# A change to a kernel

A Trainium2 kernel in raw Bass. Each change is traced through the code before it is run; then its result is given, and at the end why.

## The inputs

From the reference program:

~~~python
D_MODEL = 1024
BATCH = 1
SEQ = 512
DEPTH = 1
MIX_WIDTH = D_MODEL
SB_WIDTH = D_MODEL // 2
SB_HEADS = 8
SB_HEAD_DIM = SB_WIDTH // SB_HEADS
POOL_WIDTH = MIX_WIDTH - SB_WIDTH
POOL_WINDOWS = (2, 4, 8, 16)
POOL_GROUPS = len(POOL_WINDOWS)
POOL_GROUP_DIM = POOL_WIDTH // POOL_GROUPS
IN_WIDTH = 3 * SB_WIDTH + POOL_WIDTH
D_FF = -(-8 * D_MODEL // (3 * 256)) * 256
Q_BLOCK = 128
N_MOD = 6
EPS = 1e-6
CHUNK = 64
SSD_EXPAND = 2
SSD_INNER = SSD_EXPAND * D_MODEL
SSD_HEAD_DIM = 64
SSD_HEADS = SSD_INNER // SSD_HEAD_DIM
SSD_GROUPS = 4
SSD_HPG = SSD_HEADS // SSD_GROUPS
SSD_STATE = 128
SSD_CONV = 4
SSD_XBC = SSD_INNER + 2 * SSD_GROUPS * SSD_STATE
SCONV_DIM = D_MODEL
SCONV_K = 3
FFN_HIDDEN = ((8 * D_MODEL + 767) // 768) * 256
IN_SIZES = (SSD_INNER, SSD_XBC, SSD_HEADS, SCONV_DIM, SCONV_DIM, SCONV_DIM, D_MODEL, D_MODEL)
IN_DIM = sum(IN_SIZES)
IN_SPLITS = tuple(int(v) for v in np.cumsum(IN_SIZES)[:-1])
_drawn_inputs = setup_inputs
def setup_inputs(seed=0):
    out = dict(first_inputs(seed))
    for name, value in second_inputs(seed + 1).items():
        if name != "x":
            out[name + "_2"] = value
    return out
def setup_inputs(seed=0):
    import zlib
    import numpy as np
    out = dict(_drawn_inputs(seed))
    spreads = {}
    factors = {'b_cond': 2.863, 'ssd_conv_b_2': 8.0, 'ssd_norm_w_2': 2.842, 'norm_ffn_w_2': 2.799}
    for name, (base, spread) in spreads.items():
        noise = np.random.default_rng([zlib.crc32(name.encode()), seed]).standard_normal(out[name].shape)
        drawn = base * np.exp(spread * noise) if base else spread * noise
        out[name] = __import__('jax').numpy.asarray(drawn.astype(out[name].dtype))
    for name, factor in factors.items():
        out[name] = (out[name] * factor).astype(out[name].dtype)
    return out
~~~

## The kernel

This version passes the check below. Parts that the changes do not touch are left out, as marked.

~~~python
from contextlib import ExitStack
import concourse.bass as bass
from concourse import mybir
F32 = mybir.dt.float32
F32R = mybir.dt.float32r
ALU = mybir.AluOpType
ACT = mybir.ActivationFunctionType
P = 128
T = 512
D = 1024
KT = D // P
FT = 2816 // P
NCH = T // P
EPS = 1e-6
RING = 4
R0 = 4
LEAD = 3
HEADS = 8
# ... lines 19 to 26 left out
QKVU = ["q0", "k0", "v0", "q1", "k1", "v1", "u0", "q2", "k2", "v2", "u1", "q3", "k3", "v3", "u2", "u3"]
EARLY = 4
BETWEEN = [("v1",), ("u0",), ("q2", "k2"), ("v2", "u1"), ("q3", "k3"), ("v3",), ("u2",), ("u3",)]
def nth(kind, p):
# ... lines 31 to 38 stand in the diff
U_GU2, U_DN2, U_END = 212, 256, 288
STEPS = 2 * KT
BESIDE = {0: ("sc", 2), 1: ("sc", 3), 2: ("sc", 4), 3: ("bc", 1), 4: ("sc", 5), 5: ("sc", 6), 6: ("sc", 7), 7: ("bc", 2),
          8: ("pj", 0), 9: ("pj", 1), 10: ("pj", 2), 11: ("bc", 3), 12: ("pj", 3), 13: ("pj", 4), 14: ("pj", 5), 15: ("pj", 6)}
PARTS_OF = {"sc": ("c", "x", "b"), "bc": ("B", "C"), "pj": ("gb", "pj")}
def beside(kind, m):
    return [(part, m) for part in PARTS_OF[kind]]
def mixer_units():
    order = beside("bc", 0) + beside("sc", 0) + beside("sc", 1)
# ... lines 48 to 65 left out
HL_WO = KT + JOINTS * (KT - len(POOL_L))
# ... lines 67 to 86 left out
C, NC = {}, 0
for _n, _k in _CONS:
    C[_n] = NC
    NC += _k
def hybrid_blocks(nc, w8, w22, wcond, wdt, wpool, vecs, cons, atts, sels, xin, out):
# ... lines 92 to 94 left out
    def sem(name):
        return ctx.enter_context(nc.semaphore(name))
    with ctx:
        con = sb("con", [P, NC])
# ... lines 99 to 104 left out
        acum_rows = nc.dram_tensor("acum_rows", (32, T), F32, kind="Internal").ap()
        raw = sb("raw", [P, RING, 1024])
        whi = sb("whi", [P, RING, 1024], F32R)
        wlo = sb("wlo", [P, RING, 1024], F32R)
# ... lines 109 to 116 left out
        gffn = sb("gffn", [P, KT])
        halves = sb("halves", [P, 32])
        def region(build):
            with ExitStack() as s:
                return build(lambda name, shape, dt=F32, stack=s: sb(name, shape, dt, stack))
        def phase_a(a):
# ... lines 123 to 127 left out
            t.update(h1l=a("h1l", [P, KT, T], F32R), mixh=a("mixh", [P, KT, T], F32R),
                     mixl=a("mixl", [P, KT, T], F32R), cond=a("cond", [P, RING, 1024]), macc=a("macc", [P, 2, 1024]),
# ... lines 130 to 133 left out
            t.update(qh=a("qh", [P, 2, T], F32R), kh=a("kh", [P, 2, T], F32R), vT=a("vT", [P, T]), vtok=a("vtok", [P, 2, NCH, P]),
                     pw=a("pw", [P, NZ]),
                     padA=a("padA", [P, 16 + T]), padB=a("padB", [P, 16 + T]), padC=a("padC", [P, 16 + T]),
                     pooled=a("pooled", [P, T]), wp=a("wp", [P, 4, P]))
# ... lines 138 to 153 left out
        mix2, h2h, h2l, fh1, fl1, hth, sqx, sg1, ff1, wdtr = region(phase_f)
# ... lines 155 to 166 left out
        def phase_e(a):
# ... lines 168 to 186 left out
                     cbm=a("cbm", [P, NCH, P]))
            t.update(btok=a("btok", [P, NCH, P]), atg=a("atg", [32, T]),
                     xr=a("xr", [P, 2, 3 + T]), cx=a("cx", [P, 2, T]), th=a("th", [P, T]), xs=a("xs", [P, 2, T]),
# ... lines 190 to 200 stand in the diff
        raw_in = [sem(f"raw_in{j}") for j in range(RING)]
        cond_in = [sem(f"cond_in{j}") for j in range(RING)]
        s_vec, s_con, s_att, s_wp, s_wdt, s_out, out_ready = map(
            sem, ("s_vec", "s_con", "s_att", "s_wp", "s_wdt", "s_out", "out_ready"))
        s_x = [sem(f"s_x{e}") for e in range(2)]
        s_keep, s_back, wd_zero, dtt_ready, dtr_done = map(sem, ("s_keep", "s_back", "wd_zero", "dtt_ready", "dtr_done"))
# ... lines 207 to 214 stand in the diff
        ht_ready, hs_ready, hh_ready, hl_ready, hl_pool, upd_ready, res_ready = map(
            sem, ("ht_ready", "hs_ready", "hh_ready", "hl_ready", "hl_pool", "upd_ready", "res_ready"))
        qkvu_ready, vtr_done, vtok_ready = map(sem, ("qkvu_ready", "vtr_done", "vtok_ready"))
        qkl_ready = sem("qkl_ready")
        late_ready, z_done, az_ready, e_ready, l_ready, sp_ready, sph_ready, spl_ready = map(
            sem, ("late_ready", "z_done", "az_ready", "e_ready", "l_ready", "sp_ready", "sph_ready", "spl_ready"))
        mask_done, cum_done, w_ready, pv_done, mixh_ready, mixl_ready = map(
            sem, ("mask_done", "cum_done", "w_ready", "pv_done", "mixh_ready", "mixl_ready"))
        pad_zero, pstep, pooled_ready, pooly_done, poolh_ready, pooll_ready = map(
            sem, ("pad_zero", "pstep", "pooled_ready", "pooly_done", "poolh_ready", "pooll_ready"))
        gs_ready, us_ready = map(sem, ("gs_ready", "us_ready"))
        mix_ready, sg_ready, ff_ready, fh_ready, fl_ready = map(
            sem, ("mix_ready", "sg_ready", "ff_ready", "fh_ready", "fl_ready"))
        c_ready, pr_ready, cstep, cv_ready, vh_ready, vl_ready, sgb_ready, mrg_ready = map(
            sem, ("c_ready", "pr_ready", "cstep", "cv_ready", "vh_ready", "vl_ready", "sgb_ready", "mrg_ready"))
        xr_ready, tap, conv_ready, bc_ready, dt_done, dt_v, dt_a, acum_done, atok_ready = map(
            sem, ("xr_ready", "tap", "conv_ready", "bc_ready", "dt_done", "dt_v", "dt_a", "acum_done", "atok_ready"))
# ... lines 232 to 245 left out
        def con_(name, lo=0, n=P, rows=P):
            return con[0:rows, C[name] + lo:C[name] + lo + n]
# ... lines 248 to 278 left out
        def _(sp):
# ... lines 280 to 308 left out
            sp.dma_start(con[:, :], cons[:, :]).then_inc(s_con, 16)
            def load_in(u):
                kind, p = QKVU[u]
                load_unit(u, u % RING, w8_at(4 * int(p) + "qkvu".index(kind)))
# ... lines 313 to 315 left out
                load_scale(0, i)
            load_in(0)
            load_in(1)
# ... lines 319 to 327 stand in the diff
            for u in range(RING, 2 * RING):
                load_in(u)
            for j in range(RING):
                load_cond(16 + j)
            for h in range(HEADS - 1):
# ... lines 333 to 342 left out
            sp.dma_start(wdtr[:, :, :], wdt[:, :, :]).then_inc(s_wdt, 16)
            down(U_DN1, 0)
            def load_rows(s):
# ... lines 346 to 348 left out
                rows = acum_rows[2 * s:2 * s + 2, :].unsqueeze(0).broadcast_to([P, 2, T])
# ... lines 350 to 411 left out
        def _(pe):
            def banks(taken, nb=4):
                n = len(taken)
                def wait(i, j):
                    it, pos = (i, j - nb) if j >= nb else (i - 1, j - nb + n)
                    s, base = taken[pos]
                    each = sum(r[0] is s for r in taken)
# ... lines 419 to 424 left out
            def unit(u, j, oh, ol, k0, n, bank, first=True, last=True, each=None, order=None, late=False):
                pe.wait_ge(hi_ready, u + 1)
                for i, k in enumerate(order or range(n - late)):
                    if each is not None:
                        pe.wait_ge(*each(k))
                    w = slice(k * P, (k + 1) * P)
                    pe.matmul(bank, whi[:, j, w], oh[:, k0 + k, :], start=first and i == 0, stop=False)
                    pe.matmul(bank, whi[:, j, w], ol[:, k0 + k, :], start=False, stop=False)
                pe.wait_ge(lo_ready, u + 1)
                for i, k in enumerate(order or range(n - late)):
                    mm = pe.matmul(bank, wlo[:, j, k * P:(k + 1) * P], oh[:, k0 + k, :], start=False,
                                   stop=last and i == n - 1)
                if late:
                    pe.wait_ge(*each(n - 1))
                    mm = strip(j, oh, ol, k0, n - 1, bank, slice(0, T), False, last)
                mm.then_inc(unit_used, 1)
# ... lines 441 to 462 left out
            def mod_sum(m):
                pe.wait_ge(cond_used, KT * m + KT)
                if m == 2:
                    pe.wait_ge(mod_ready, 3)
                for k in range(KT):
                    mm = pe.matmul(PR[:, 3, KT * m + k:KT * m + k + 1], macc[:, m % 2, k * P:(k + 1) * P],
                                   con_("ones", 0, 1), start=True, stop=True)
                mm.then_inc(msum_done, 1)
            def mod_part(m, ks, used):
                pe.wait_ge(cond_used, used)
                for k in ks:
                    mm = pe.matmul(PR[:, 3, KT * m + k:KT * m + k + 1], macc[:, m, k * P:(k + 1) * P], con_("ones", 0, 1),
                                   start=False, stop=True, skip_group_check=True)
                mm.then_inc(msum_done, 1)
            def early(u, part, other, k, start=False, stop=False):
                return pe.matmul(in_bank(u), part[:, u, k * P:(k + 1) * P], other[:, k, :], start=start, stop=stop)
            def early_pair(ks, between=None):
                for u in range(2):
                    pe.wait_ge(hi_ready, u + 1)
                    for k in ks:
                        if u == 0:
                            pe.wait_ge(*xa_high(k))
                        early(u, whi, mixh, k, start=k == 0)
                pe.wait_ge(lo_ready, 1)
                for k in ks:
                    early(0, wlo, mixh, k)
                for k in ks:
                    pe.wait_ge(xa_low, k + 1)
                    early(1, whi, mixl, k)
                    early(0, whi, mixl, k, stop=k == KT - 1)
                if between is not None:
                    between()
# ... lines 495 to 523 stand in the diff
            pe.wait_ge(s_con, 16)
# ... lines 525 to 535 stand in the diff
                elif u < EARLY + 3:
                    pe.wait_ge(qkl_ready, 2)
                else:
                    pe.wait_ge(qkvu_ready, u - 1)
# ... lines 540 to 543 left out
                else:
                    unit(u, u % RING, h1h, h1l, 0, KT, in_bank(u))
            def first_whole(u):
# ... lines 547 to 553 stand in the diff
                for k in range(KT):
                    pe.matmul(in_bank(u), wlo[:, u % RING, k * P:(k + 1) * P], h1h[:, k, :], start=False, stop=False)
                for k in range(KT):
# ... lines 557 to 559 left out
                mm.then_inc(unit_used, 1)
            def v_turn(p):
                pe.wait_ge(qkvu_ready, EARLY if p == 0 else nth("v", p) + 1)
                if p >= 1:
                    pe.wait_ge(vtok_ready, p)
                if p >= 2:
                    pe.wait_ge(pooll_ready, p - 1)
# ... lines 567 to 605 left out
            def pool_map(g):
# ... lines 607 to 612 left out
                pe.matmul(PR[:, 2, :], wp[:, g, :], pooled[:, :], start=True, stop=True).then_inc(pooly_done, 1)
# ... lines 614 to 616 left out
            for h in range(HEADS):
# ... lines 618 to 627 left out
                    pool_map(h // 2 - 1)
                if h in (2, 4, 6):
                    mod_sum(1 + h // 2)
# ... lines 631 to 647 stand in the diff
                    pe.wait_ge(mix_ready, R0 + 4 * e + j + 1)
                    if e == 0:
                        pe.wait_ge(lo_ready, u + 1)
# ... lines 651 to 656 left out
                    mm.then_inc(half_done if e == 0 else unit_used, 1)
# ... lines 658 to 680 left out
            def gate_up(first, first_u, hh, hl, ready, gate_taken, up_taken):
                wait = banks([gate_taken, up_taken] * 2)
                with pe.Fori(first, FT // 2) as i:
                    for j in range(4):
                        wait(i, j)
                        unit(4 * i + (first_u + j), j, hh, hl, 0, KT, PR[:, j, :],
                             each=ready if j == 0 else None)
# ... lines 688 to 705 left out
            for e, c in enumerate(HALF):
                for j, (k0, nk) in enumerate(DOWN_K):
# ... lines 708 to 713 left out
                    if e == 1:
                        mm.then_inc(unit_used, 1)
# ... lines 716 to 719 left out
            def mixed(name, oh=None, ol=None, k0=0, each=None):
# ... lines 721 to 726 left out
                unit(u, u % RING, h3h if oh is None else oh, h3l if ol is None else ol, k0, KT, bank(name),
                     first=kind != "A1", last=kind != "A0", each=each)
            def first_units():
                pe.wait_ge(dt_v, 1)
# ... lines 731 to 739 stand in the diff
                            if e == 0 and k == 0:
                                pe.wait_ge(lo_ready, U_SC + j + 1)
                            mm = strip(j, h3h, h3l, 0, k, PR[:, j, :], c, k == 0, k == KT - 1)
                            if e == 1 and k == KT - 1:
                                mm.then_inc(unit_used, 1)
                    if e == 0:
                        x_sum(3)
                        pe.wait_ge(lo_ready, U_SC + 4)
                    for k in range(KT):
                        mm = strip(3, h3h, h3l, 0, k, PR[:, 3, :], c, k == 0, k == KT - 1)
# ... lines 750 to 758 stand in the diff
                for n, m in enumerate(("upto", "after", "ones")):
                    mm = pe.matmul(AX[:, 1, n * P:(n + 1) * P], con_(m), da[:, :, :].rearrange("p c h -> p (c h)"),
                                   start=True, stop=True)
                mm.then_inc(acum_done, 1)
                for c in range(NCH):
                    mm = pe.matmul(AX[0:32, 0, c * P:(c + 1) * P], da[:, c, :], con_("upto"), start=True, stop=True,
                                   skip_group_check=True)
# ... lines 766 to 870 left out
            for j in range(4):
                wait(0, j)
                unit(U_GU2 + j, j, h4h, h4l, 0, KT, PR[:, j, :],
                     each=(lambda k: (hl_ready, HL_WO + k + 1)) if j == 0 else None, late=j == 0)
# ... lines 875 to 906 left out
        def _(act):
            def hi(i, per, c):
                j = c % RING
                if not isinstance(i, int) or per * i + c >= RING:
                    act.wait_ge(unit_used, per * i + (c - RING + 1))
                act.wait_ge(raw_in[j], (per // RING * 16) * i + 16 * (c // RING + 1))
                act.activation(whi[:, j, :], raw[:, j, :], ACT.Copy).then_inc(hi_ready, 1)
# ... lines 914 to 934 left out
            def x_squares(q, ks):
                for k in ks:
                    if k == 0 and q >= 1:
                        act.wait_ge(sqx_done, q)
                    act.wait_ge(res_ready, KT * q + k + 1)
                    act.activation(sqx[:, k, :], x[:, k, HALF[q % 2]], ACT.Square).then_inc(sqx_ready, 1)
            def split_half(q, hh, ks, shift=None):
                for k in ks:
                    act.wait_ge(ht_ready, KT + KT * q + k + 1)
                    h, dst = hth[:, k % RING, :], hh[:, k, HALF[q % 2]]
                    if shift is None:
                        ins = act.activation(dst, h, ACT.Copy)
                    elif k in POOL_L:
                        act.activation(h, h, ACT.Identity, bias=shift(k)).then_inc(hs_ready, 1)
                        act.wait_ge(hs_ready, len(POOL_L) * q + POOL_L.index(k) + 1)
                        ins = act.activation(dst, h, ACT.Copy)
                    else:
                        ins = act.activation(dst, h, ACT.Identity, bias=shift(k))
                    ins.then_inc(hh_ready, 1)
            def h1_high(k):
                act.wait_ge(xa_full, k + 1)
                act.activation(h1h[:, k, :], xn[:, k, :], ACT.Identity, bias=mod[:, k:k + 1]).then_inc(h1_ready, 1)
            for s in (mix_ready, sg_ready):
                act.sem_inc(s, R0)
            act.sem_inc(hh_ready, KT)
# ... lines 960 to 969 left out
            hi(0, 4, 0)
            xa(2)
            hi(0, 4, 1)
            for k in range(4):
                xa_whole(k)
            hi(0, 4, 2)
            act.wait_ge(mod_ready, 2)
            for k in range(4, KT):
                xa(k)
            for k in range(4, KT):
                xa_whole(k)
# ... lines 981 to 991 stand in the diff
                if kind == 0:
                    if p >= 2:
                        act.wait_ge(z_done, 4 * p - 4)
                    ins = act.activation(qh[:, p % 2, :], PR[:, u % 2, :], ACT.Copy, scale=0.125)
# ... lines 996 to 1007 left out
                ins.then_inc(qkvu_ready, 1)
# ... lines 1009 to 1014 left out
            def soft(h):
# ... lines 1016 to 1025 left out
                for n, (c, w, _) in enumerate(PARTS):
# ... lines 1027 to 1029 left out
                    act.activation(sph[:, c:c + w], sp_[:, c:c + w], ACT.Copy).then_inc(sph_ready, 1)
# ... lines 1031 to 1039 left out
            def pool_high(g):
                act.wait_ge(pooly_done, g + 1)
                act.activation(mixh[:, 4 + g, :], PR[:, 2, :], ACT.Copy, scale=vec_("pool_scale", g)).then_inc(
                    poolh_ready, 1)
# ... lines 1044 to 1054 stand in the diff
            act.activation(late[:, :, :], att[:, :, :], ACT.Copy).then_inc(late_ready, 1)
            hi(0, 4, 6)
            in_step(4)
            for h in range(HEADS):
# ... lines 1059 to 1076 left out
            def keep(slot, v, bank, dst, c):
                act.wait_ge(vacc, v)
                act.activation(sq[:, slot, 0:c.stop - c.start], bank[:, c], ACT.Square).then_inc(msq_ready, 1)
                act.activation(dst[:, c], bank[:, c], ACT.Copy).then_inc(mix_ready, 1)
            def out_piece(n):
                m, c = PIECES_OUT[n]
                act.wait_ge(*((half_done, n - 3) if 4 <= n < KT else (unit_used, U_OUT + m + 1)))
                keep(n % 2, V_OUT + max(n - 1, 0), PR[:, m % 4, :], mix1[:, m, :], c)
            def shift1(k):
# ... lines 1086 to 1090 left out
            for n in range(4, KT):
                out_piece(n)
            mix_rms(0)
            out_piece(8)
            hi(0, 4, U_GU1)
# ... lines 1096 to 1107 stand in the diff
            mix_rms(1)
            split_half(0, h2h, (4, 5, 6, 7), shift1)
            x_squares(1, range(KT))
            x_rms(1)
            split_half(1, h2h, range(KT), shift1)
            def feed_forward(n, first_u, sg, ff, fh):
                def pair(i, early=False):
                    for b in range(2):
                        hi(i, 4, first_u + 2 * b + LEAD + (early and b == 0))
                        if n == 1:
                            act.wait_ge(unit_used, 4 * i + (first_u + 2 * b + 1))
# ... lines 1119 to 1125 left out
                        act.activation(tile(fh, 2 * i + b), ff[:, b, :], ACT.Copy).then_inc(fh_ready, 1)
                if n == 1:
                    pair(0, early=True)
# ... lines 1129 to 1137 stand in the diff
                act.wait_ge(*((half_done, 5) if n == KT - 1 else (unit_used, U_DN1 + 4 * m + 4)))
                keep(n % 2, V_DN1 + n - 1, PR[:, (0, 1, 2)[n - 6], :], mix2[:, m, :], c)
            with act.Fori(0, KT // 2 - 1) as i:
                for b in range(2):
                    for j in range(4):
                        hi(i, 8, U_DN1 + 4 * b + j + LEAD)
                    act.wait_ge(unit_used, 8 * i + (U_DN1 + 4 * b + 4))
# ... lines 1145 to 1149 left out
            down_piece(7)
            mix_rms(2)
            hi(0, 4, U_SC)
            x_squares(2, (0, 1))
# ... lines 1154 to 1162 stand in the diff
            hi(0, 4, U_SC + 3)
            split_half(2, h3h, range(3, KT))
            x_squares(3, range(KT))
            x_rms(3)
            split_half(3, h3h, range(KT))
            def ahead(name):
                if AT[name] >= U_SC + 4:
                    hi(0, 4, AT[name] + LEAD)
                act.wait_ge(unit_used, AT[name] + 1)
            def taken(name):
# ... lines 1173 to 1176 left out
                act.activation(xr[:, n % 2, 3:], bank(name), ACT.Copy).then_inc(xr_ready, 1)
# ... lines 1178 to 1182 left out
            def part(name):
# ... lines 1184 to 1189 left out
                if kind == "c":
                    if m >= 2:
                        act.wait_ge(pr_ready, m - 1)
                    act.activation(cb[:, m % 2, :], bank(name), ACT.Copy).then_inc(c_ready, 1)
                elif kind == "b":
                    act.wait_ge(cv_ready, m + 1)
                    act.activation(vh[:, m, :], cv[:, m % 2, :], ACT.Copy).then_inc(vh_ready, 1)
                elif kind == "gb":
                    if m >= 2:
                        act.wait_ge(mrg_ready, m - 1)
                    act.activation(sgb[:, m % 2, :], bank(name), ACT.Sigmoid).then_inc(sgb_ready, 1)
            def v_square(s):
                act.wait_ge(yv_ready, s + 1)
                act.wait_ge(vacc, V_SSD - 1 + s)
# ... lines 1204 to 1210 stand in the diff
            hi(0, 4, U_SC + 5)
            part(("c", 0))
            hi(0, 4, U_SC + 6)
# ... lines 1214 to 1216 left out
            act.activation(ea[:, :], vec[:, V["a_log"]:V["a_log"] + 32], ACT.Exp).then_inc(dt_a, 1)
            act.preload_act_table_set("natural_log_exp_and_others")
            act.wait_ge(dt_v, 4)
            act.activation(dte[:, :, :], dte[:, :, :], ACT.Exp).then_inc(dt_a, 1)
            act.wait_ge(dt_a, 3)
            act.activation(dte[:, :, :], dte[:, :, :], ACT.Ln, bias=1.0).then_inc(dt_a, 1)
# ... lines 1223 to 1321 left out
        def _(dve):
# ... lines 1323 to 1325 left out
            def half_h(q, scale, shift, hh, hl, beside=lambda k: None):
# ... lines 1327 to 1348 left out
            def half_x(q, mix, gate, beside=lambda k: None):
                c = HALF[q % 2]
                dve.wait_ge(r_ready, 2 * q + 2)
                def residual(k):
                    dve.wait_ge(upd_ready, KT * q + k + 1)
                    dve.tensor_tensor(x[:, k, c], x[:, k, c], step_half(q, k), ALU.add).then_inc(res_ready, 1)
                for k in range(KT):
                    if k >= 2:
                        dve.wait_ge(res_ready, KT * q + k - 1)
                    dve.scalar_tensor_tensor(step_half(q, k), mix[:, k, c], gate[:, k:k + 1], r_half(q), ALU.mult,
                                             ALU.mult).then_inc(upd_ready, 1)
                    if k > 0:
                        residual(k - 1)
                    beside(k)
                residual(KT - 1)
            def mod_unit(at):
                j, (m, k) = at % RING, divmod(at, KT) if at >= 2 * KT else (0, at - KT)
                dve.wait_ge(cond_in[j], 16 * (at // RING + 1))
                if k == 0:
                    if m >= 2:
                        dve.wait_ge(msum_done, max(m, 3))
                    ins = dve.tensor_scalar(macc[:, m % 2, :], cond[:, j, :], cvec[:, k:k + 1], None, ALU.mult)
                else:
                    dve.wait_ge(cond_used, at)
                    ins = dve.scalar_tensor_tensor(macc[:, m % 2, :], cond[:, j, :], cvec[:, k:k + 1],
                                                   macc[:, m % 2, :], ALU.mult, ALU.add)
                ins.then_inc(cond_used, 1)
            def mod_scale(e, i):
# ... lines 1377 to 1381 left out
                for a in range(2):
                    part, k = cond[:, j, 512 * a:512 * a + 512], 2 * i + a
# ... lines 1384 to 1390 left out
            def scale(e):
                c = slice(4 * e, 4 * e + 4)
                dve.wait_ge(msum_done, e + 1)
                dve.scalar_tensor_tensor(amix[:, c], PR[:, 3, KT + 4 * e:KT + 4 * e + 4], 1.0, cols("g_mix_pre", 4 * e, 4),
                                         ALU.add, ALU.mult).then_inc(mod_ready, 1)
            def norm_x(k):
                dve.tensor_tensor(xn[:, k, :], x[:, k, :], AX[:, 1, :], ALU.mult).then_inc(ht_ready, 1)
# ... lines 1398 to 1404 left out
            def h1_lower(k):
                dve.wait_ge(h1_ready, k + 1)
                dve.scalar_tensor_tensor(h1l[:, k, :], xn[:, k, :], mod[:, k:k + 1], h1h[:, k, :], ALU.add,
                                         ALU.subtract).then_inc(hl_ready, 1)
            for s in (gs_ready, us_ready, ff_ready):
                dve.sem_inc(s, R0)
# ... lines 1411 to 1422 left out
            xa(3)
            for k in range(4):
                xa_lower(k)
# ... lines 1426 to 1434 stand in the diff
                xa_lower(k)
            for n in range(1, KT):
                mod_unit(KT + n)
            dve.wait_ge(msum_done, 3)
            dve.tensor_scalar(mod[:, 0:KT], PR[:, 3, 0:KT], 1.0, None, ALU.mult).then_inc(mod_ready, 1)
# ... lines 1440 to 1467 stand in the diff
            def mask(h):
                for n, (_, _, blocks) in enumerate(PARTS):
# ... lines 1470 to 1491 left out
            def pooling(g):
                dve.wait_ge(qkvu_ready, nth("u", g) + 1)
                src = padA
                for s in range(g + 1):
                    dst, w = (padB, padC)[s % 2], 1 << s
                    pool_step(dve.tensor_tensor(dst[:, 16:], src[:, 16:], src[:, 16 - w:16 - w + T], ALU.add))
                    dve.wait_ge(pstep, counts["pool"])
                    src = dst
                if g >= 1:
                    dve.wait_ge(pooly_done, g)
                pool_step(dve.scalar_tensor_tensor(pooled[:, :], src[:, 16:], 1.0 / (2 << g), padA[:, 16:], ALU.mult,
                                                   ALU.subtract))
                pool_step(dve.tensor_tensor(pfix[:, :], src[:, 16:32], con_("inv", 16 * g, 16), ALU.mult))
                dve.wait_ge(pstep, counts["pool"])
                dve.tensor_tensor(pooled[:, 0:16], pfix[:, :], padA[:, 16:32], ALU.subtract).then_inc(pooled_ready, 1)
# ... lines 1507 to 1510 left out
            def pair_low(p):
                dve.wait_ge(mixh_ready, p + 1)
                dve.tensor_tensor(mixl[:, p, :], AX[:, 3, :], mixh[:, p, :], ALU.subtract).then_inc(mixl_ready, 1)
            def qk_low(kind, p):
                u = nth(kind, p)
                dve.wait_ge(qkvu_ready, u + 1)
# ... lines 1517 to 1519 left out
                dve.scalar_tensor_tensor(dst[:, p % 2, :], in_bank(u), 0.125 if kind == "q" else 1.0, src[:, p % 2, :],
                                         ALU.mult, ALU.subtract).then_inc(qkl_ready, 1)
            for h in range(HEADS):
# ... lines 1523 to 1525 left out
                if h in (2, 4, 6):
                    pair_low(h // 2 - 1)
                if h == 7:
# ... lines 1529 to 1544 stand in the diff
                dve.wait_ge(msq_ready, per * i + (first + c + 1))
                dve.wait_ge(vacc, per * i + (v0 + c))
                dve.tensor_tensor(ssum[:, :], ssum[:, :], sq[:, slot, :], ALU.add).then_inc(vacc, 1)
# ... lines 1548 to 1552 left out
            def out_piece(n):
                add_piece(PIECES_OUT, n, 0, V_OUT)
# ... lines 1555 to 1561 left out
            dve.tensor_tensor(gffn[:, :], mod[:, 40:48], cols("g_ffn_post"), ALU.mult).then_inc(mod_ready, 1)
            for n in range(4, KT):
                out_piece(n)
# ... lines 1565 to 1572 stand in the diff
                done = FT * (n - 1)
                with dve.Fori(0, FT // 2) as i:
                    for b in range(2):
                        if n == 1:
                            dve.wait_ge(sg_ready, 2 * i + (R0 + done + b + 1))
                            dve.wait_ge(unit_used, 4 * i + (first_u + 2 * b + 2))
                            dve.tensor_tensor(ff[:, b, :], sg[:, b, :], PR[:, 2 * b + 1, :], ALU.mult).then_inc(ff_ready, 1)
                        else:
                            dve.wait_ge(unit_used, 4 * i + (first_u + 2 * b + 1))
# ... lines 1582 to 1584 left out
                            dve.wait_ge(unit_used, 4 * i + (first_u + 2 * b + 2))
# ... lines 1586 to 1588 left out
                            dve.tensor_tensor(ff[:, b, :], ff[:, b, :], sg[:, b, :], ALU.mult).then_inc(ff_ready, 1)
                        dve.wait_ge(fh_ready, 2 * i + (done + b + 1))
                        dve.tensor_tensor(tile(fl, 2 * i + b), ff[:, b, :], tile(fh, 2 * i + b), ALU.subtract).then_inc(
# ... lines 1592 to 1602 stand in the diff
            with dve.Fori(0, KT // 2 - 1) as i:
                for b in range(2):
                    accumulate(i, 2, b, b, N_OUT, V_DN1)
# ... lines 1606 to 1612 stand in the diff
            dve.memset(pr[:, :, 0:2], 0.0).then_inc(pad_zero, 1)
            dve.wait_ge(dt_done, 1)
            dve.memset(xr[:, :, 0:3], 0.0).then_inc(pad_zero, 1)
            dve.wait_ge(pad_zero, 5)
            def conv4(name):
# ... lines 1618 to 1621 left out
                if n >= 2 and CONVS[n - 2][0] != "xs":
                    dve.wait_ge(bc_ready, sum(c[0] != "xs" for c in CONVS[:n - 1]))
                dve.tensor_scalar(cx[:, n % 2, :], xr[:, n % 2, 0:T], vec_("conv_w", chan), vec_("conv_b", chan), ALU.mult,
                                  ALU.add).then_inc(tap, 1)
                for k in (1, 2, 3):
                    dve.wait_ge(tap, 3 * n + k)
                    dve.scalar_tensor_tensor(cx[:, n % 2, :], xr[:, n % 2, k:k + T], vec_("conv_w", chan + 24 * k),
                                             cx[:, n % 2, :], ALU.mult, ALU.add).then_inc(tap if k < 3 else conv_ready, 1)
            def part(name):
# ... lines 1631 to 1713 left out
                dve.scalar_tensor_tensor(xs[:, s % 2, :], th[:, :], 1.0, cx[:, CONVS.index(("xs", s)) % 2, :], ALU.add,
                                         ALU.mult).then_inc(xs_ready, 1)
# ... lines 1716 to 1811 left out
def kernel(**inputs):
# ... lines 1813 to 1822 left out
    z, xs, b_, c_ = (tiles(w2[:, s:s + n]) for s, n in ((0, 2048), (2048, 2048), (4096, 512), (4608, 512)))
# ... lines 1824 to 1868 left out
~~~

## The check

Each version is built for the chip and then run in the instruction-level simulator with its race detector on. The run must end, and the outputs must be finite and agree with the reference within bounds. A version can fail by a data race, a semaphore race, a deadlock, NaN or inf, wrong values, a read of memory that it has not written, or a refusal by the build. The simulator fills memory that was never written with NaN and refuses most reads of bytes that still belong to an earlier tile.

## Change 1, to the kernel above

~~~diff
--- before.py
+++ after.py
@@ -31,8 +31,8 @@
     return QKVU.index(f"{kind}{p}")
 def lows(u):
     return sum(name[0] in "qk" for name in QKVU[:u + 1])
-OUT_K = (0, 1, 2, 4, 5, 6, 7, 3)
-SUMS_OUT = {(1, 7): (0, 1), (2, 2): (2,), (2, 5): (3,), (2, 7): (4,), (3, 0): (5,), (3, 1): (6,), (3, 2): (7,)}
+OUT_K = (0, 1, 2, 4, 5, 6, 3, 7)
+SUMS_OUT = {(1, 7): (0, 1), (2, 2): (2,), (2, 4): (3,), (2, 5): (4,), (2, 6): (5,), (2, 7): (6,), (3, 0): (7,)}
 SUMS_GU1 = {6: (0,), 7: (1, 2)}
 U_IN, U_OUT, U_GU1, U_DN1 = 0, 16, 24, 68
 U_SC, U_WO = 100, 204
@@ -190,11 +190,11 @@
                      xdt=a("xdt", [P, NCH, P]), xde=a("xde", [P, 3, P]), seg=a("seg", [P, 2, NCH, P]),
                      st=a("st", [P, 3, P]))
             with ExitStack() as s:
-                t.update(wdth=a("wdth", [P, 32 * KT + 96], F32R, s), wdtl=a("wdtl", [P, 32 * KT + 96], F32R, s))
+                t.update(wdt2=a("wdt2", [P, 64 * KT + 64], F32R, s), twice=a("twice", [P, 32], F32, s))
             t.update(eab=a("eab", [P, T]), yb=a("yb", [P, T]), gz=a("gz", [P, T]), abc_b=a("abc_b", [P, 2, T]))
             return t.values()
         (x_re, h3h, h3l, yh, vh, vl, cb, pr, cv, yl, yy, mh, ml, sga, ta, sgb, dt, dte, da, dta, ea, atok, toend, dec, cbm,
-         btok, atg, xr, cx, th, xs, xdt, xde, seg, st, wdth, wdtl, eab, yb, gz, abc_b) = region(phase_e)
+         btok, atg, xr, cx, th, xs, xdt, xde, seg, st, wdt2, twice, eab, yb, gz, abc_b) = region(phase_e)
         PR = ctx.enter_context(nc.psum_tensor("PR", [P, 4, T], F32))
         AX = ctx.enter_context(nc.psum_tensor("AX", [P, 4, T], F32))
         AXf = AX[:, :, :].rearrange("p a b -> p (a b)")
@@ -207,8 +207,9 @@
         hi_ready, lo_ready, unit_used, cond_used = map(sem, ("hi_ready", "lo_ready", "unit_used", "cond_used"))
         cvec_ready, mod_ready, msum_done, shift_ready, bias_ready, scale_step = map(
             sem, ("cvec_ready", "mod_ready", "msum_done", "shift_ready", "bias_ready", "scale_step"))
+        bias_step = sem("bias_step")
         xa_scalar, xa_vector, xa_low, xa_full, h1_ready = map(sem, ("xa_scalar", "xa_vector", "xa_low", "xa_full", "h1_ready"))
-        bias_rows, rows_taken, bias_done, q_whole = map(sem, ("bias_rows", "rows_taken", "bias_done", "q_whole"))
+        rows_taken, bias_done, q_whole = map(sem, ("rows_taken", "bias_done", "q_whole"))
         sq_ready, sq_used, ss_ready, ln_ready, r_ready = map(sem, ("sq_ready", "sq_used", "ss_ready", "ln_ready", "r_ready"))
         msq_ready, vacc = map(sem, ("msq_ready", "vacc"))
         half_done, sqx_ready, sqx_done = map(sem, ("half_done", "sqx_ready", "sqx_done"))
@@ -319,9 +320,8 @@
             for i in range(4):
                 load_scale(1, i)
             load_in(2)
+            load_in(3)
             for n in range(KT):
-                if n == 4:
-                    load_in(3)
                 load_cond(KT + n, n)
             sp.dma_start(att[:, :, :], atts[:, :, :]).then_inc(s_att, 16)
             sp.dma_start(wp[:, :, :], wpool[:, :, :]).then_inc(s_wp, 16)
@@ -495,29 +495,28 @@
                 pe.wait_ge(lo_ready, 2)
                 for k in ks:
                     early(1, wlo, mixh, k, stop=k == KT - 1)
-            def early_unit(u, between=None):
+            def early_unit(u, ks, between=None):
                 pe.wait_ge(hi_ready, u + 1)
-                for k in range(KT):
+                for k in ks:
                     early(u, whi, mixh, k, start=k == 0)
                     early(u, whi, mixl, k)
                 if between is not None:
                     between()
                 pe.wait_ge(lo_ready, u + 1)
+                for k in ks:
+                    early(u, wlo, mixh, k, stop=k == KT - 1)
+            def shift_rows(u):
+                pe.wait_ge(shift_ready, 2)
                 for k in range(KT):
-                    early(u, wlo, mixh, k, stop=k == KT - 1)
-            def shift_rows():
-                pe.wait_ge(shift_ready, 2)
-                for u in (0, 2):
-                    for k in range(KT):
-                        for part in (whi, wlo):
-                            mm = pe.matmul(AX[0:2, 3, u * P:(u + 2) * P], shifts[:, k, :], part[:, u:u + 2, k * P:(k + 1) * P],
-                                           start=k == 0 and part is whi, stop=k == KT - 1 and part is wlo,
-                                           skip_group_check=True)
-                    mm.then_inc(unit_used, 2)
-            def shift_columns():
-                pe.wait_ge(rows_taken, 1)
-                for u in range(EARLY):
-                    mm = pe.matmul(AX[:, 0, u:u + 1], pooled[0:2, u * P:(u + 1) * P], con_("ones", 0, 1, rows=2), start=True,
+                    for part in (whi, wlo):
+                        mm = pe.matmul(AX[0:2, 3 - u // 2 * 2, 0:2 * P], shifts[:, k, :], part[:, u:u + 2, k * P:(k + 1) * P],
+                                       start=k == 0 and part is whi, stop=k == KT - 1 and part is wlo,
+                                       skip_group_check=True)
+                mm.then_inc(unit_used, 2)
+            def shift_columns(u):
+                pe.wait_ge(rows_taken, u // 2 + 1)
+                for n in (u, u + 1):
+                    mm = pe.matmul(AX[:, 0, n:n + 1], pooled[0:2, n * P:(n + 1) * P], con_("ones", 0, 1, rows=2), start=True,
                                    stop=True, skip_group_check=True)
                 mm.then_inc(bias_done, 1)
             pe.wait_ge(s_vec, 16)
@@ -525,11 +524,15 @@
             pe.matmul(PR[:, 3, 0:16], con_("ident"), vec[:, V["b_cond"]:V["b_cond"] + 16], start=True, stop=True)
             sumsq(range(KT))
             mod_part(1, range(4), 4)
-            early_pair(range(4), between=lambda: mod_part(1, range(4, KT), 8))
+            early_pair(range(4))
+            early_unit(2, range(4))
+            early_unit(3, range(4), between=lambda: mod_part(1, range(4, KT), 8))
             early_pair(range(4, KT))
-            early_unit(2)
-            early_unit(3, between=lambda: mod_part(0, range(KT), 16))
-            shift_rows()
+            early_unit(2, range(4, KT))
+            early_unit(3, range(4, KT), between=lambda: mod_part(0, range(KT), 16))
+            shift_rows(0)
+            shift_rows(2)
+            shift_columns(0)
             def in_unit(u):
                 if u == EARLY:
                     pe.wait_ge(mod_ready, 3)
@@ -547,7 +550,7 @@
                 pe.wait_ge(hi_ready, u + 1)
                 for k in range(KT):
                     if k == 4:
-                        shift_columns()
+                        shift_columns(2)
                     pe.wait_ge(h1_ready, k + 1)
                     pe.matmul(in_bank(u), whi[:, u % RING, k * P:(k + 1) * P], h1h[:, k, :], start=k == 0, stop=False)
                 pe.wait_ge(lo_ready, u + 1)
@@ -631,17 +634,29 @@
                 values(h)
                 if h == 6:
                     pool_map(2)
-            mod_sum(5)
             pool_map(3)
-            for m in range(4):
-                if m == 0:
-                    pe.wait_ge(qkvu_ready, 16)
+            def out_first():
+                pe.wait_ge(qkvu_ready, 16)
+                pe.wait_ge(hi_ready, U_OUT + 1)
+                for i, k in enumerate(OUT_K):
+                    pe.wait_ge(*((mixl_ready, k + 1) if k < 4 else (pooll_ready, k - 3)))
+                    pe.matmul(PR[:, 0, :], whi[:, 0, k * P:(k + 1) * P], mixh[:, k, :], start=i == 0, stop=False)
+                    pe.matmul(PR[:, 0, :], whi[:, 0, k * P:(k + 1) * P], mixl[:, k, :], start=False, stop=False)
+                    if i == 5:
+                        pe.wait_ge(lo_ready, U_OUT + 1)
+                        for k2 in OUT_K[:6]:
+                            pe.matmul(PR[:, 0, :], wlo[:, 0, k2 * P:(k2 + 1) * P], mixh[:, k2, :], start=False, stop=False)
+                for i, k in enumerate(OUT_K[6:]):
+                    mm = pe.matmul(PR[:, 0, :], wlo[:, 0, k * P:(k + 1) * P], mixh[:, k, :], start=False, stop=i == 1)
+                mm.then_inc(unit_used, 1)
+            out_first()
+            for m in range(1, 4):
                 if m == 2:
+                    mod_sum(5)
                     pe.wait_ge(pooll_ready, 4)
                 if m == 3:
                     pe.wait_ge(mod_ready, 4)
-                unit(U_OUT + m, m, mixh, mixl, 0, KT, PR[:, m, :], order=OUT_K,
-                     each=(lambda k: (mixl_ready, k + 1) if k < 4 else (pooll_ready, k - 3)) if m == 0 else None)
+                unit(U_OUT + m, m, mixh, mixl, 0, KT, PR[:, m, :], order=OUT_K)
             for e, c in enumerate(HALF):
                 for j in range(4):
                     u = U_OUT + 4 + j
@@ -731,9 +746,9 @@
                 for e, c in enumerate(HALF):
                     for k in range(KT):
                         pe.wait_ge(*h_low(2 + e, k))
-                        for n, (hx, wx) in enumerate(((h3h, wdth), (h3l, wdth), (h3h, wdtl))):
-                            mm = pe.matmul(AX[:, 1, c], wx[:, 32 * k:32 * k + P], hx[:, k, c], start=k == 0 and n == 0,
-                                           stop=k == KT - 1 and n == 2)
+                        for n, hx in enumerate((h3h, h3l)):
+                            mm = pe.matmul(AX[:, 1, c], wdt2[:, 64 * k:64 * k + P], hx[:, k, c], start=k == 0 and n == 0,
+                                           stop=k == KT - 1 and n == 1)
                         if e == 1 and k == KT - 1:
                             mm.then_inc(dt_done, 1)
                         for j in range(3):
@@ -750,9 +765,10 @@
                 mm.then_inc(unit_used, 1)
             def dt_turn():
                 pe.wait_ge(dtt_ready, 1)
+                pe.wait_ge(wd_zero, 3)
                 for c in range(NCH):
-                    mm = pe.transpose(AX[:, 0, 32 * c:32 * c + 32], sgb[0:32, 0, c * P:(c + 1) * P],
-                                      con_("ident", 0, 32, rows=32))
+                    mm = pe.matmul(AX[:, 0, 32 * c:32 * c + 32], sgb[0:64, 0, c * P:(c + 1) * P], twice[0:64, :],
+                                   start=True, stop=True)
                 mm.then_inc(dtr_done, 1)
             def dt_running():
                 pe.wait_ge(dt_v, 6)
@@ -981,11 +997,11 @@
             hi(0, 4, 3)
             act.wait_ge(mod_ready, 3)
             act.activation(shifts[:, :, 0], mod[:, 0:KT], ACT.Copy).then_inc(shift_ready, 1)
-            for k in range(3):
+            for k in range(6):
                 h1_high(k)
             hi(0, 4, 4)
-            for k in range(3, KT):
-                h1_high(k)
+            h1_high(6)
+            h1_high(7)
             def in_result(u):
                 p, kind = int(QKVU[u][1]), "qkvu".index(QKVU[u][0])
                 act.wait_ge(unit_used, u + 1)
@@ -1044,11 +1060,12 @@
             def pair_high(p):
                 act.wait_ge(pv_done, 2 * p + 2)
                 act.activation(mixh[:, p, :], AX[:, 3, :], ACT.Copy).then_inc(mixh_ready, 1)
-            act.wait_ge(bias_ready, 2)
+            act.wait_ge(bias_ready, 1)
             act.activation(kh[:, 0, :], PR[:, 1, :], ACT.Identity, bias=bias[:, 1:2]).then_inc(qkvu_ready, 1)
             for p in range(2):
                 act.wait_ge(q_whole, p + 1)
                 act.activation(qh[:, p, :], pw[:, p * T:(p + 1) * T], ACT.Copy).then_inc(qkvu_ready, 1)
+            act.wait_ge(bias_ready, 2)
             act.activation(vT[:, :], PR[:, 2, :], ACT.Identity, bias=bias[:, 2:3]).then_inc(qkvu_ready, 1)
             hi(0, 4, 5)
             act.wait_ge(s_att, 16)
@@ -1096,12 +1113,12 @@
             x_squares(0, (0, 1, 2))
             out_piece(9)
             hi(0, 4, U_GU1 + 1)
-            x_squares(0, (3, 4, 5))
-            out_piece(10)
-            x_squares(0, (6, 7))
+            x_squares(0, range(3, KT))
             hi(0, 4, U_GU1 + 2)
             x_rms(0)
-            split_half(0, h2h, (0, 1), shift1)
+            split_half(0, h2h, (0,), shift1)
+            out_piece(10)
+            split_half(0, h2h, (1,), shift1)
             out_piece(11)
             split_half(0, h2h, (2, 3), shift1)
             hi(0, 4, U_GU1 + 3)
@@ -1129,9 +1146,10 @@
                 with act.Fori(1 if n == 1 else 0, FT // 2) as i:
                     pair(i)
             feed_forward(1, U_GU1, sg1, ff1, fh1)
-            act.wait_ge(wd_zero, 2)
+            act.wait_ge(wd_zero, 1)
             act.wait_ge(s_wdt, 16)
-            act.activation(wdth[:, 0:32 * KT], wdtr[:, :, :].rearrange("p a b -> p (a b)"), ACT.Copy).then_inc(dt_a, 1)
+            wdt_high = wdt2[:, 0:64 * KT].rearrange("p (k n) -> p k n", k=KT)[:, :, 0:32]
+            act.activation(wdt_high, wdtr[:, :, :], ACT.Copy).then_inc(dt_a, 1)
             act.preload_act_table_set("natural_log_exp_and_others")
             def down_piece(n):
                 m, c = PIECES_DN[n]
@@ -1154,9 +1172,8 @@
             hi(0, 4, U_SC + 1)
             x_squares(2, (2, 3, 4))
             hi(0, 4, U_SC + 2)
-            x_squares(2, (5,))
+            x_squares(2, (5, 6, 7))
             down_piece(8)
-            x_squares(2, (6, 7))
             x_rms(2)
             mix_rms(3)
             split_half(2, h3h, (0, 1, 2))
@@ -1204,7 +1221,7 @@
                 act.activation(sq[:, s % 2, :], yy[:, s, :], ACT.Square).then_inc(vsq_ready, 1)
             act.wait_ge(pad_zero, 5)
             act.wait_ge(dt_done, 1)
-            act.activation(sgb[0:32, 0, :], AX[0:32, 1, :], ACT.Copy).then_inc(dtt_ready, 1)
+            act.activation(sgb[0:64, 0, :], AX[0:64, 1, :], ACT.Copy).then_inc(dtt_ready, 1)
             taken(("B", 0))
             hi(0, 4, U_SC + 4)
             taken(("C", 0))
@@ -1426,9 +1443,10 @@
             for i in range(4):
                 mod_scale(1, i)
             dve.wait_ge(s_x[1], 16)
-            for k in range(4, KT):
+            norm_x(4)
+            scale(1)
+            for k in range(5, KT):
                 norm_x(k)
-            scale(1)
             dve.wait_ge(mod_ready, 2)
             mod_unit(KT)
             for k in range(4, KT):
@@ -1440,28 +1458,38 @@
             dve.wait_ge(shift_ready, 1)
             dve.wait_ge(mod_ready, 3)
             dve.tensor_tensor(shifts[:, :, 1], mod[:, 0:KT], shifts[:, :, 0], ALU.subtract).then_inc(shift_ready, 1)
-            for k in range(3):
-                h1_lower(k)
-            dve.wait_ge(unit_used, EARLY)
-            dve.tensor_copy(pooled[0:2, :], AX[0:2, 3, :]).then_inc(rows_taken, 1)
-            for k in range(3, 6):
-                h1_lower(k)
-            dve.wait_ge(bias_done, 1)
-            dve.tensor_copy(bias[:, 0:EARLY], AX[:, 0, 0:EARLY]).then_inc(bias_ready, 1)
-            dve.tensor_scalar(bias[:, 4:6], AX[:, 0, 0:EARLY:3], 0.125, None, ALU.mult).then_inc(bias_ready, 1)
-            dve.wait_ge(bias_ready, 2)
+            def rows(u):
+                dve.wait_ge(unit_used, u + 2)
+                dve.tensor_copy(pooled[0:2, u * P:(u + 2) * P], AX[0:2, 3 - u // 2 * 2, 0:2 * P]).then_inc(rows_taken, 1)
+            def columns(u):
+                q = 4 + u // 2
+                dve.wait_ge(bias_done, u // 2 + 1)
+                dve.tensor_copy(bias[:, u:u + 2], AX[:, 0, u:u + 2]).then_inc(bias_step, 1)
+                dve.tensor_scalar(bias[:, q:q + 1], AX[:, 0, 3 * (u // 2):3 * (u // 2) + 1], 0.125, None, ALU.mult).then_inc(
+                    bias_step, 1)
+                dve.wait_ge(bias_step, u + 2)
+                dve.sem_inc(bias_ready, 1)
             def whole_q(p):
                 dve.tensor_scalar(pw[:, p * T:(p + 1) * T], in_bank(3 * p), 0.125, bias[:, 4 + p:5 + p], ALU.mult,
                                   ALU.add).then_inc(q_whole, 1)
             def whole_q_low(p):
                 dve.wait_ge(qkvu_ready, p + 2)
                 dve.tensor_tensor(ql[:, p, :], pw[:, p * T:(p + 1) * T], qh[:, p, :], ALU.subtract).then_inc(qkl_ready, 1)
+            for k in range(3):
+                h1_lower(k)
+            rows(0)
+            h1_lower(3)
+            h1_lower(4)
+            rows(2)
+            h1_lower(5)
+            columns(0)
             whole_q(0)
             h1_lower(6)
             h1_lower(7)
             dve.wait_ge(qkvu_ready, 1)
             dve.scalar_tensor_tensor(kl[:, 0, :], PR[:, 1, :], bias[:, 1:2], kh[:, 0, :], ALU.add,
                                      ALU.subtract).then_inc(qkl_ready, 1)
+            columns(2)
             whole_q(1)
             whole_q_low(0)
             whole_q_low(1)
@@ -1529,16 +1557,22 @@
                     pool_low(2)
                 if h in (2, 4):
                     pooling(h // 2 - 1)
+                if h == HEADS - 1:
+                    break
                 for n in range(16 + 4 * h, 20 + 4 * h):
                     if n == 18 + 4 * h and h in (2, 4):
                         qk_low("q", h // 2 + 1)
                     mod_unit(n)
                 if h in (0, 2, 4):
                     qk_low("k", h // 2 + 1)
-                if h in (6, 7):
-                    pooling(h - 4)
+                if h == 6:
+                    pooling(2)
+            pooling(3)
+            mod_unit(44)
             pair_low(3)
             pool_low(3)
+            for n in range(45, 48):
+                mod_unit(n)
             dve.wait_ge(msum_done, 7)
             dve.tensor_tensor(mod[:, 16:48], PR[:, 3, 16:48], cols("b_cond", 16, 32), ALU.add).then_inc(mod_ready, 1)
             def accumulate(i, per, c, slot, first, v0):
@@ -1565,8 +1599,7 @@
             dve.wait_ge(mod_ready, 7)
             h_1 = (lambda k: affn[:, k:k + 1], lambda k: mod[:, 24 + k:25 + k], h2h, h2l)
             half_x(0, mix1, gmix, lambda k: out_piece({2: 8, 4: 9}[k]) if k in (2, 4) else None)
-            out_piece(10)
-            half_h(0, *h_1, lambda k: out_piece(11) if k == 1 else None)
+            half_h(0, *h_1, lambda k: out_piece(10 + k) if k < 2 else None)
             half_x(1, mix1, gmix)
             half_h(1, *h_1)
             def feed_forward(n, first_u, sg, ff, fh, fl):
@@ -1592,11 +1625,13 @@
                             fl_ready, 1)
             feed_forward(1, U_GU1, sg1, ff1, fh1, fl1)
             dve.wait_ge(unit_used, U_DN1)
-            dve.memset(wdth[:, 32 * KT:].bitcast(F32), 0.0).then_inc(wd_zero, 1)
-            dve.memset(wdtl[:, 32 * KT:].bitcast(F32), 0.0).then_inc(wd_zero, 1)
+            dve.memset(wdt2[:, 64 * KT:].bitcast(F32), 0.0).then_inc(wd_zero, 1)
+            for e in range(2):
+                dve.tensor_copy(twice[32 * e:32 * e + 32, :], con[32 * e:32 * e + 32, C["ident"] + 32 * e:C["ident"] + 32 * e + 32]
+                                ).then_inc(wd_zero, 1)
             dve.wait_ge(dt_a, 1)
-            dve.tensor_tensor(wdtl[:, 0:32 * KT], wdtr[:, :, :].rearrange("p a b -> p (a b)"), wdth[:, 0:32 * KT],
-                              ALU.subtract).then_inc(dt_v, 1)
+            wdt_parts = wdt2[:, 0:64 * KT].rearrange("p (k n) -> p k n", k=KT)
+            dve.tensor_tensor(wdt_parts[:, :, 32:64], wdtr[:, :, :], wdt_parts[:, :, 0:32], ALU.subtract).then_inc(dt_v, 1)
             def down_piece(n):
                 add_piece(PIECES_DN, n, N_OUT, V_DN1)
             dve.memset(ssum[:, :], 0.0).then_inc(vacc, 1)
@@ -1606,7 +1641,8 @@
             down_piece(6)
             down_piece(7)
             h_2 = (lambda k: cols("norm_mix_w_2", k, 1), None, h3h, h3l)
-            half_x(2, mix2, gffn, lambda k: down_piece(8) if k == 6 else None)
+            half_x(2, mix2, gffn)
+            down_piece(8)
             half_h(2, *h_2)
             half_x(3, mix2, gffn)
             half_h(3, *h_2)
~~~

### Trace

1. Hunks in order.
- `OUT_K`, `SUMS_OUT`: order of the out units' contraction tiles, and the places of the x sums.
- `wdth`, `wdtl` become `wdt2` [P, 576] and `twice` [P, 32], 608 floats against 704.
- Semaphores: `bias_step` added, `bias_rows` dropped.
- SP: `load_in(3)` ahead of the eight `load_cond(KT + n, n)`.
- PE early: `early_unit` takes `ks`; `shift_rows` and `shift_columns` split in two (AX banks 3, 1, 0); units 2 and 3 start on tiles 0-3; `mod_part(1, range(4, KT))` moves from `early_pair` into `early_unit(3, range(4))`.
- PE out: `out_first`, with `mod_sum(5)` moved to m == 2.
- PE dt: two matmuls per k; `dt_turn` becomes a K = 64 matmul with `twice`.
- ACT: order of `h1_high`, `bias_ready` waits, `out_piece(10)`, the squares and `down_piece(8)`; wider `sgb` copy.
- DVE: `scale(1)` after `norm_x(4)`; bias by pairs; `pooling(3)` and `mod_unit(44..47)` reordered; `twice` built; piece order.

2. SP. `load_in(3)` fills `raw` slot 3, the first use of that slot among the printed unit loads. The cond loads follow it on the queue. The body of `load_unit` is left out, so any wait inside it is not visible. Nothing printed makes this move block.

3. PE early sequence, run by hand. `mod_part(1, range(4), 4)` waits `cond_used` 4 and takes `msum_done` to 1. `early_pair(range(4))` waits `hi_ready` 1 and 2, `lo_ready` 1 and 2, and the xa semaphores for k 0-3; it now has no `between`. `early_unit(2, range(4))` waits `hi_ready` 3, runs, then waits `lo_ready` 3. `early_unit(3, range(4), between=...)` begins with `pe.wait_ge(hi_ready, u + 1)`, that is 4. Only after its eight high matmuls does `between()` run `mod_part(1, range(4, KT), 8)`, which takes `msum_done` to 2. Question: can `hi_ready` reach 4 while `msum_done` is still 1?

4. ACT side of that question. The printed order is `hi(0, 4, 0)`, `xa(2)`, `hi(0, 4, 1)`, four `xa_whole`, `hi(0, 4, 2)`, then `act.wait_ge(mod_ready, 2)`, then `xa(k)` and `xa_whole(k)` for 4-7, and only then `hi(0, 4, 3)`. Each `hi` ends with `.then_inc(hi_ready, 1)`. Before the `mod_ready` wait the counter is therefore 3. The fourth increment belongs to unit 3 and lies behind that wait. The change moves nothing here; it only reorders `h1_high` after `hi(0, 4, 3)`.

5. Who raises `mod_ready` to 2? DVE's `scale(e)` does `dve.wait_ge(msum_done, e + 1)` and then increments `mod_ready`. `scale(0)` needs 1 and gives 1; `scale(1)` needs 2 and gives 2. The third increment is `mod[:, 0:KT]`, which sits behind `dve.wait_ge(msum_done, 3)` and after `scale(1)` on the same queue. Moving `scale(1)` to just after `norm_x(4)` does not remove its wait on `msum_done` 2.

6. Is there another source of `msum_done`? The count is fixed by the code: three `mod_part` calls, then `mod_sum` for m = 2, 3, 4, 5, giving 7, which agrees with `dve.wait_ge(msum_done, 7)`. The second increment can only be the `mod_part` inside `early_unit(3, range(4))`. Lines 960 to 969 of ACT are left out, but an extra `hi_ready` increment there would break the `u + 1` numbering that every unit uses.

7. The chain closes on itself. PE waits for `hi_ready` 4. ACT, with `hi_ready` at 3, waits for `mod_ready` 2. DVE, in `scale(1)`, waits for `msum_done` 2. PE would give that only after its present wait. Before the change `between` sat in `early_pair(range(4))`, which needs `hi_ready` 2 only. The Trainium skill's page on debugging hangs names an unsatisfiable set of semaphore waits as a usual cause of a kernel hang, and this is one on every schedule.

8. The other places, briefly. `out_first`: high over 0, 1, 2, 4, 5, 6; low over the same six at i == 5; high over 3 and 7; low over 3 and 7 with stop on the last. All sixteen high and eight low products are present. Its waits are `mixl_ready` for k < 4 and `pooll_ready` k - 3 otherwise, so tile 7 waits 4.

`mod_sum(5)` needs `cond_used` 48. DVE runs `mod_unit(45..47)` after `pool_low(3)`, with no wait on the out units. `mod_sum(5)` precedes unit m = 3, whose `mod_ready` 4 wait keeps it off PR bank 3. That ordering holds.

9. Out sums. Sums 0-7 need `x_squares(0, 0..7)`, which now run before `out_piece(10)`. They need `out_piece(9)`, hence `unit_used` U_OUT + 6, given at the end of j = 1; sum 3 stands at (2, 4), later. DVE's `half_x(0)` adds pieces 8 and 9 only, and 10 and 11 move into `half_h(0)`, matching ACT's split(0), piece 10, split(1), piece 11. The body of `half_h` is left out, so its exact interleaving is not confirmed. For `down_piece(8)`, both engines now place it after the eight residuals and squares, so they agree.

10. Weights of dt. For k = 7 the slice is 448 to 576, ending in the memset tail. Rows 0-31 of AX bank 1 sum the high part and rows 32-63 the low part, each against `h3h` and `h3l`. `twice` gets `con[0:32, ident + 0..31]` and `con[32:64, ident + 32..63]`, both identities, so the K = 64 product adds the two parts and transposes. `pe.wait_ge(wd_zero, 3)` covers memset plus two copies. ACT waits `wd_zero` 1, the memset, which follows `dve.wait_ge(unit_used, U_DN1)`; its strided write touches columns 64k to 64k + 31, which neither the memset nor `twice` covers.

11. Bias pairs. `rows(0)` reads AX bank 3 after `unit_used` 2, `rows(2)` reads bank 1 after 4. `shift_columns(0)` waits `rows_taken` 1, `shift_columns(2)` waits 2. `columns(0)` brings `bias_step` to 2 and `columns(2)` to 4, matching `u + 2`. The q columns read are 0 and 3, as before. `columns(0)` reads AX bank 0 after `bias_done` 1; `shift_columns(2)` can then write columns 2 and 3 of the same bank once `rows_taken` is 2, while DVE may still be in `columns(0)`. The Trainium skill's PSUM page says that a TensorE write and a VectorE access on one bank and quadrant collide whatever the columns. PE does wait for h1 tiles first, but no printed wait on `bias_ready` or `bias_step` precedes that write, so a collision looks possible. It lies later than the early sequence.

12. Weighing. The cycle of steps 3 to 7 is met in the early projection units, before any shift row or bias column, and it does not depend on timing. The possible bank conflict of step 11 is never reached. The forecast is that PE, ACT and DVE stop on `hi_ready` 4, `mod_ready` 2 and `msum_done` 2, and the run does not end.

Verdict before the run: it deadlocks (chance of passing: 3 in 100).

### Result

The version deadlocked.

~~~text
DeadlockException: Deadlock detected!
simulate(): machine quiescent with 46 timeline(s) still parked — deadlock:
  core 0 I-687: parked on SemWait { wait: SyncWait { sync_type: semaphore, id: 122, ant_name: Some("hi_ready"), wait_mode: sem_ge_reg, wait_value: None, wait_reg: Some("Pool_tmp_684") }, receive_overhead_ns: 35 }
  core 0 I-7360: parked on SemWait { wait: SyncWait { sync_type: semaphore, id: 127, ant_name: Some("mod_ready"), wait_mode: sem_ge_imm, wait_value: Some(2), wait_reg: None }, receive_overhead_ns: 4 }
  core 0 I-81: parked on SemWait { wait: SyncWait { sync_type: semaphore, id: 125, ant_name: Some("cond_used"), wait_mode: sem_ge_imm, wait_value: Some(9), wait_reg: None }, receive_overhead_ns: 0 }
  core 0 I-914: parked on SemWait { wait: SyncWait { sync_type: semaphore, id: 122, ant_name: Some("hi_ready"), wait_mode: sem_ge_imm, wait_value: Some(4), wait_reg: None }, receive_overhead_ns: 29 }
[cut]
~~~

## Trying a fix

Step 7 found it: I-914's `hi_ready` 4 is PE's wait in `early_unit(3, range(4))`, I-7360's `mod_ready` 2 likely ACT's. `msum_done` 2 must come before that wait, so unit 2 takes `between`. Step 11's bank overlap gets a `bias_ready` 1 wait.

~~~diff
--- before.py
+++ after.py
@@ -526,6 +526,6 @@
             mod_part(1, range(4), 4)
             early_pair(range(4))
-            early_unit(2, range(4))
-            early_unit(3, range(4), between=lambda: mod_part(1, range(4, KT), 8))
+            early_unit(2, range(4), between=lambda: mod_part(1, range(4, KT), 8))
+            early_unit(3, range(4))
             early_pair(range(4, KT))
             early_unit(2, range(4, KT))
@@ -551,4 +551,5 @@
                 for k in range(KT):
                     if k == 4:
+                        pe.wait_ge(bias_ready, 1)
                         shift_columns(2)
                     pe.wait_ge(h1_ready, k + 1)
~~~

Unit 2 needs only `hi_ready` 3, which ACT gives before its `mod_ready` 2 wait, so `scale(1)` gets `msum_done` 2 and the cycle opens. Counts and space stay as they were. The main risk is a fault in the later reordering or in the `wdt2` path that the deadlock hid. Chance of passing: 77 in 100.

The patched version passed the check.

The pass confirms that the cycle is cured; the patched version was not run on a chip. The printed messages name no engine for I-914 and show no wait on `msum_done`, as the list is cut; the match with PE and DVE rests on the code. The added `bias_ready` 1 wait can only hold PE longer, so it is the move of `between` that ended the deadlock. No run tested the `bias_ready` 1 wait alone, so the bank overlap is not proven a fault of this check. That wait holds unit 4's product on tile 4 until `columns(0)` ends, giving up that overlap. Moving `hi(0, 4, 3)` ahead of ACT's `mod_ready` 2 wait is another place, and would leave `between` in unit 3; it rests on the left-out body of `load_unit`.

## Why change 1 failed

A `wait_ge` whose missing increment sits behind it, through other engines, never ends; the code's own queue order shows this. In the earlier kernel `between` stood inside `early_pair(range(4))`, behind weight waits no higher than `hi_ready` 2 and `lo_ready` 1, and those needed nothing from `scale(1)`. A chip would hang too (not run), by the same order of waits.

The trace in hindsight. Steps 3 to 7 decided it, and their cycle holds.

Step 7's "which needs `hi_ready` 2 only" leaves out `lo_ready` 1 and the xa semaphores, which also stood before `between`; none of them depended on `msum_done` 2.

Step 9 is false in "Sums 0-7 need ... They need `out_piece(9)`": `x_squares(0, (0, 1, 2))` precedes `out_piece(9)`, so only sums 3 to 7 need it. Its "10 and 11 move into `half_h(0)`" holds for piece 10 alone: piece 11 was already there, at `k == 1`.

Step 11's possible bank conflict was not reached in the failing run. The patched version puts a wait before it, so its pass does not settle whether the check would have refused the overlap.

Steps 2, 4, 6 and 9 rested partly on left-out lines (`load_unit`, ACT before `hi(0, 4, 0)`, `half_h`).

To carry over. When work that increments a semaphore moves later in its engine's program, list the waits that now stand before it and check that none of their increments depends, through other engines, on that work.
